# A change to a kernel

A Trainium2 kernel in raw Bass. Each change is traced through the code before it is run; then its result is given, and at the end why.

## The inputs

From the reference program:

~~~python
D_MODEL = 1024
BATCH = 1
SEQ = 512
DEPTH = 2
D_ATTN = 512
ATTN_HEADS = 4
ATTN_QK_DIM = 64
ATTN_V_DIM = 128
Q_BLOCK = 128
REL_BUCKETS = 32
REL_MAX_DISTANCE = 128
SUBLN_EPS = 1e-5
D_HYENA = 512
HYENA_ORDER = 2
HYENA_SHORT_CONV = 3
N_DIRS = 2
FILTER_BANDS = 16
FILTER_EMB = 2 * FILTER_BANDS + 1
FILTER_WIDTH = 64
FAST_DECAY_PCT = 0.3
SLOW_DECAY_PCT = 1.5
DECAY_TARGET = 1e-2
NORM_EPS = 1e-6
FILTER_CH = N_DIRS * HYENA_ORDER * D_HYENA
W_IN_COLS = 4 * D_ATTN + 4 * D_HYENA + 2 * D_MODEL
GDN_HEADS = 4
GDN_DK = 128
GDN_DV = 128
GDN_CHUNK = 64
CONV_K = 4
MLA_HEADS = 8
MLA_Q_LORA = 384
MLA_KV_LORA = 256
MLA_NOPE = 128
MLA_ROPE = 64
MLA_DV = 128
ROPE_THETA = 10000.0
LRU_WIDTH = 512
LRU_BLOCKS = 8
LRU_BW = LRU_WIDTH // LRU_BLOCKS
RG_C = 8.0
RMS_EPS = 1e-6
L2_EPS = 1e-6
GDN_WIDTH = GDN_HEADS * GDN_DV
MLA_WIDTH = MLA_HEADS * MLA_DV
MIX_WIDTH = GDN_WIDTH + MLA_WIDTH + LRU_WIDTH
MLA_QK = MLA_NOPE + MLA_ROPE
IN_WIDTH = sum(IN_SPLITS)
def setup_inputs(seed=0):
    out = dict(first_inputs(seed))
    for name, value in second_inputs(seed + 1).items():
        if name != "x":
            out[name + "_2"] = value
    return out
def setup_inputs(seed=0):
    import zlib
    import numpy as np
    out = dict(_drawn_inputs(seed))
    spreads = {}
    factors = {'conv_b': 6.359,
     'flt_b1': 3.507,
     'flt_b2': 2.712,
     'flt_freq': 8.0,
     'norm_gain_2': 8.0,
     'gdn_out_norm_2': 8.0,
     'mla_q_norm_2': 8.0,
     'mla_kv_norm_2': 8.0,
     'lru_conv_b_2': 4.9,
     'lru_b_r_2': 27.911,
     'lru_b_i_2': 8.0,
     'final_norm_2': 26.775}
    for name, (base, spread) in spreads.items():
        noise = np.random.default_rng([zlib.crc32(name.encode()), seed]).standard_normal(out[name].shape)
        drawn = base * np.exp(spread * noise) if base else spread * noise
        out[name] = __import__('jax').numpy.asarray(drawn.astype(out[name].dtype))
    for name, factor in factors.items():
        out[name] = (out[name] * factor).astype(out[name].dtype)
    return out
~~~

## The kernel

This version passes the check below. Parts that the changes do not touch are left out, as marked.

~~~python
import math
from contextlib import ExitStack
import numpy as np
import concourse.bass as bass
from concourse import mybir
P = 128
S = 512
D = 1024
KB = 1024
BASE = 16512
F32 = mybir.dt.float32
F32R = mybir.dt.float32r
# ... lines 13 to 32 left out
class Lane:
# ... lines 34 to 46 left out
    def op(self, fn, *a, w=(), sig=True, **kw):
        self.wait(*w)
        if sig:
            self.sem.n += 1
            self.q.append((fn, a, kw, self.sem.handle, 1))
            return (self.sem, self.sem.n)
        self.q.append((fn, a, kw, None, 0))
        return None
    def dma(self, dst, src, sem, w=()):
        self.wait(*w)
        sem.n += 16
        self.q.append((self.eng.dma_start, (dst, src), {}, sem.handle, 16))
        return (sem, sem.n)
# ... lines 60 to 68 left out
        self.free = list(range(len(items)))
    def take(self):
        i = self.free.pop(0)
        return i, self.items[i], self.rel[i]
# ... lines 73 to 75 left out
class Banks:
    def __init__(self, k, ids):
        self.k = k
        self.ids = list(ids)
    def take(self):
        b = next(b for b in self.k.bank_free if b in self.ids)
        self.k.bank_free.remove(b)
        return b, self.k.bank[b], self.k.bank_rel[b]
    def any(self):
        return any(b in self.ids for b in self.k.bank_free)
    def give(self, b, *toks):
        self.k.bank_free.append(b)
        self.k.bank_rel[b] = toks
# ... lines 89 to 93 left out
class Core:
    def __init__(self, nc, ctx, ins, out, dbg):
        self.nc = nc
        self.ctx = ctx
        self.ins = ins
# ... lines 99 to 105 left out
        self.sp = Lane(nc.sync, self.sem())
        self.outs = []
        self.names = []
        self.nn = 0
        self.bank = [ctx.enter_context(nc.psum_tensor(f"ps{i}", [P, 512], F32)) for i in range(8)]
        self.bank_rel = [() for _ in range(8)]
        self.bank_free = list(range(8))
# ... lines 113 to 121 left out
    def dram(self, name, shape, dt=F32):
        return self.nc.dram_tensor(name, shape, dt, kind="Internal").ap()
    def dump(self, name, ap, w, f32=None):
        if self.dbg is None or (self.dbg != "all" and name not in self.dbg):
            return
        shape = [int(x) for x in ap.shape]
        o = self.nc.dram_tensor("dbg_" + name, shape, F32, kind="ExternalOutput").ap()
        src = ap if f32 is None else f32
        self.names.append("dbg_" + name)
        self.outs.append(self.sp.dma(o, src, self.sem(), w=w))
class Weights:
    NRAW = 3
# ... lines 134 to 137 left out
        self.raw = [k.at(raw_kb + 4 * i, [1024]) for i in range(self.NRAW)]
        self.spl = [k.at(spl_kb + 8 * i, [2, 1024], F32R) for i in range(self.NSPL)]
        self.free = [(i, ()) for i in range(self.NSPL)]
# ... lines 141 to 157 left out
        self.free = [f for f in self.free if f[0] < self.NSPL]
# ... lines 159 to 165 left out
    def _load(self):
        i = len(self.loaded)
        w = self.split[i - self.NRAW] if i >= self.NRAW else ()
        self.loaded.append(self.k.sp.dma(self.raw[i % self.NRAW][:, :], self.src[i], self.dsem[i % self.NRAW], w=w))
# ... lines 170 to 173 left out
        for _ in self._parts():
            pass
    def _parts(self):
        k = self.k
        i = len(self.split)
        p, free = f = self.room()
        self.free.remove(f)
        raw, spl = self.raw[i % self.NRAW], self.spl[p]
# ... lines 182 to 221 left out
def mm3(k, ps, lhs, rhs, first, last, w=(), sig=None):
    k.pe.wait(*w)
    mm = k.nc.tensor.matmul
    k.pe.op(mm, ps, lhs[0], rhs[0], start=first, stop=False, sig=False)
    k.pe.op(mm, ps, lhs[0], rhs[1], start=False, stop=False, sig=False)
    return k.pe.op(mm, ps, lhs[1], rhs[0], start=False, stop=last, sig=last if sig is None else sig)
# ... lines 228 to 235 left out
class Filler:
# ... lines 237 to 243 left out
    def later(self, g):
        self.lights.append(g)
        return g
# ... lines 247 to 255 left out
    def light(self, n=1.5):
        self.due += n
        while self.due >= 1 and (self.urgent or self.lights):
            q = self.lights if self.urgent and self.lights and self.odd else self.urgent or self.lights
            self.odd = not self.odd
            try:
                next(q[0])
                self.due -= 1
            except StopIteration:
                q.pop(0)
                continue
            if q is self.urgent and len(q) > 1:
                q[0:2] = q[1::-1]
        if not self.urgent and not self.lights:
            self.due = 0.0
# ... lines 271 to 282 left out
    def mix(self, n, rate):
        self.owed += n
        while self.owed > 0 and self.gens:
            self.step()
            self.light(rate)
# ... lines 288 to 297 left out
def split2(k, dst, src, w, scale=None):
    nc = k.nc
    if scale is None:
        a = k.act.op(nc.scalar.copy, dst[0], src, w=w)
        d = k.dve.op(nc.vector.tensor_tensor, dst[1], src, dst[0].bitcast(F32), ALU.subtract, w=[w, a])
    else:
        a = k.act.op(nc.scalar.activation, dst[0], src, ACT.Copy, scale=scale, w=w)
        d = k.dve.op(nc.vector.scalar_tensor_tensor, dst[1], src, scale, dst[0].bitcast(F32), ALU.mult, ALU.subtract,
                     w=[w, a])
    return a, d
# ... lines 308 to 318 left out
class Norm:
# ... lines 320 to 322 left out
        self.xs = Slots([k.at(kb_xs + 4 * i, [1024]) for i in range(2)])
        self.ss = k.at(kb_small, [8])
        self.toks = []
    def scale(self, t, x, w, gain, gw=()):
        k, nc = self.k, self.k.nc
        i, xs, free = self.xs.take()
# ... lines 329 to 333 left out
    def turn(self, state, banks, hfree=()):
        k = self.k
        t, i, xs, s = state
        out = []
        for half in range(2):
# ... lines 339 to 364 left out
        b, bank, bfree = fb.take()
# ... lines 366 to 389 left out
def split_table(k, tab, j, stage, w):
    nc = k.nc
    hi, lo = (tab[:, q, 1024 * j:1024 * j + 1024] for q in range(2))
# ... lines 393 to 401 left out
def filter_mlp(k, m):
# ... lines 403 to 406 left out
    tok2 = k.sp.dma(m.w23[:, :], k.ins["fw23"], ld2)
    yield
    prev = None
# ... lines 410 to 414 left out
    for layer in range(3):
        mt = k.pe.op(nc.tensor.matmul, m.bank[:, :], w, x, start=True, stop=True, w=[tok, prev])
        yield
        t = k.dve.op(ts, y[:, :], m.bank[:, :], v[:, layer:layer + 1], v[:, 3:4], ALU.add, ALU.mult, w=[mt, prev])
        m.bank_free = t
# ... lines 420 to 429 left out
        prev = k.act.op(nc.scalar.activation, m.a[:, :], r[:, :], ACT.Sin, w=[t, mt])
        x = m.a[:, :]
        w = (m.w2 if layer == 0 else m.w3)[:, :]
# ... lines 433 to 462 stand in the diff
    r0 = 64 * l
    steps = [(o, half) for o in range(2) for half in range(2)]
    ptoks, sums = {}, {}
    def tap(n, lt):
        o, half = steps[n]
        fill.until(lambda: f.banks.any() and f.dec.free)
        i, dec, dfree = f.dec.take()
        e = k.act.op(nc.scalar.activation, dec[:, :], f.delta[n % 2][:, :], ACT.Exp, scale=k.negt[:, lt:lt + 1],
                     w=[f.da, dfree])
        f.delta_free[n % 2] = e
# ... lines 473 to 481 stand in the diff
            h = k.dve.op(st, hd[:, :], bank[:, :], FSCALE, dec[:, :], ALU.mult, ALU.mult, w=[mt, e, hfree])
            f.banks.give(b, h)
            yield
            if lt == 0:
# ... lines 486 to 490 left out
            a2 = k.dve.op(tt, pm[:, 256:512], hd[:, 0:256], hd[:, 256:512], ALU.subtract)
            f.hd.give(j, a1, a2)
            yield
            hi, lo = (f.pmr[:, q, lt, :] for q in range(2))
            free = f.pmr_free[lt // 2]
            a = k.act.op(nc.scalar.copy, hi, pm[:, :], w=[a1, a2, free])
            yield
            ad = k.dve.op(tt, lo, pm[:, :], hi.bitcast(F32), ALU.subtract, w=[a1, a2, a, free])
            f.dec.give(i, a, ad)
            ptoks[n, lt] = (a, ad)
            yield
        return rest()
    def spectra(n, e):
        banks = []
# ... lines 505 to 508 left out
        for x in range(2):
            if x:
                fill.finish(rest[n, e + 1])
            for kt, (b, bank, bfree) in enumerate(banks):
                for cs in range(2):
                    mt = mm3(k, bank[:, 256 * cs:256 * cs + 256], table(f.tab, e + cs, x, 128 * kt, 128 * kt + 128),
# ... lines 515 to 522 left out
    def combine(n, kt, mt):
        o, half = steps[n]
        banks = [sums.pop((n, e, kt)) for e in (0, 2)]
        def rest():
            (ba, A), (bb, B) = banks
            i, bs, ofree = f.bs.take()
            cp = k.act.op(nc.scalar.copy, bs[:, :], B[:, :], w=[mt, ofree])
# ... lines 530 to 532 left out
            for y, op in enumerate((ALU.add, ALU.subtract)):
                j, hs, sfree = f.hs.take()
                x = k.dve.op(tt, hs[:, :], A[:, :], bs[:, :], op, w=[mt, cp, sfree])
                t = k.sp.dma(k.H[l, o, half, kt][:, 512 * y:512 * y + 512], hs[:, :], f.hsem[j], w=[x])
                f.hs.give(j, t)
                out.append(t)
                if y:
                    f.bs.give(i, x)
# ... lines 541 to 544 left out
    def taps(n, lt, us):
        rest[n, lt] = fill.first(tap(n, lt))
        fill.mix(us, 3)
    rest = {}
    fill.mix(0.65, 3)
# ... lines 550 to 567 stand in the diff
        last = spectra(n, 2)
# ... lines 569 to 575 stand in the diff
def project_v(k, W, hT, htoks, banks, steps, out, more=lambda: None):
    units, left = {}, {u: sum(u in us for _, us in steps) for u in range(4)}
    bs = {}
    for t, us in steps:
        if t not in bs:
            bs[t] = banks.take()
        b, bank, bfree = bs[t]
        for u in us:
# ... lines 584 to 587 left out
            for c2 in range(2):
                c = 2 * u + c2
                m = mm3(k, bank[:, :], [hT[:, q, c, 128 * t:128 * t + 128] for q in range(2)],
                        [spl[:, q, 512 * c2:512 * c2 + 512] for q in range(2)], c == 0, c == 7,
                        w=[toks, bfree, htoks[t]], sig=c2 == 1)
# ... lines 593 to 598 left out
def v_copies(k, a, banks, out, w):
    for t, b, bank, m in out:
        e = k.act.op(k.nc.scalar.copy, a.v[:, t, :], bank[:, :], w=[m, w])
# ... lines 602 to 604 left out
def qk_jobs(k, fb, a):
    nc = k.nc
    def unit(j):
        def job(b, bank, t):
            def parts():
                dst = a.q if j < 4 else a.k
                free = a.free if j < 4 else a.k_free
                hi, lo = (dst[:, q, j % 4, :] for q in range(2))
# ... lines 613 to 626 left out
def lam_value(k, l, g):
    nc = k.nc
    d = k.sp.dma(g.lamv[:, :], bass.AP(k.ins["lam"].tensor, l * 256, [[0, 128], [1, 256]]), k.s_lam, w=[g.lam_free])
    m = None
    for i in range(2):
        m = k.dve.op(nc.vector.tensor_tensor_reduce, out=g.lamp[:, :], in0=g.lamv[:, 128 * i:128 * i + 64],
                     in1=g.lamv[:, 128 * i + 64:128 * i + 128], scale=1.0, scalar=0.0, op0=ALU.mult, op1=ALU.add,
                     accum_out=g.lams[:, i:i + 1], w=[d, g.lam_free, m])
    e = k.act.op(nc.scalar.activation, g.lams[:, 2:4], g.lams[:, 0:2], ACT.Exp, w=[m])
    t = k.dve.op(nc.vector.tensor_tensor, g.lams[:, 4:5], g.lams[:, 3:4], g.lams[:, 2:3], ALU.subtract, w=[e])
# ... lines 637 to 640 left out
def attention(k, l, a, g, fill, per):
    nc = k.nc
    tt, ts, st = nc.vector.tensor_tensor, nc.vector.tensor_scalar, nc.vector.scalar_tensor_tensor
    items = [(h, i) for h in range(4) for i in range(4)]
    state = {}
    qk = [a.qk_tok[h] + a.qk_tok[4 + h] for h in range(4)]
    def logits(n):
        h, i = items[n]
        if i == 0:
            g.T_use = g.T_tok[h]
# ... lines 651 to 661 stand in the diff
                         scale=1.0, scalar=-3e38, op0=ALU.add, op1=ALU.max, accum_out=s[:, c:c + 1],
                         w=[mt, efree, g.T_use, g.st_free[n % 4]])
            g.banks.give(b, m)
        neg = k.dve.op(ts, s[:, 2:4], s[:, 0:2], -1.0, None, ALU.mult, w=[m])
        for c in range(2):
            x = k.act.op(nc.scalar.activation, es[c][1][:, :], es[c][1][:, :], ACT.Exp, bias=s[:, 2 + c:3 + c],
                         accum_out=s[:, 4 + c:5 + c], w=[neg])
        state[n] = (es, s, x)
        a.qk_end = mt
# ... lines 671 to 684 left out
        b, bank, bfree = g.banks.take()
# ... lines 686 to 696 left out
        b, bank, bfree = g.ob
# ... lines 698 to 713 left out
        h, (b, bank, _), p = z
# ... lines 715 to 721 left out
        b, bank, bfree = g.banks.take()
# ... lines 723 to 766 left out
def project_uh(k, W, hT, htoks, fb, tb, fill, u, conv):
    nc = k.nc
    st = nc.vector.scalar_tensor_tensor
    def unit(j):
        def job(b, bank, t):
# ... lines 772 to 789 left out
            def turn():
# ... lines 791 to 795 left out
                def copied():
                    src = bank[:, :].rearrange("p (t n) -> p t n", t=4)
                    half, c = (j % 4) // 2, 128 * (j % 2)
                    if j < 4:
                        hi, lo = [u.hv[:, half, q, :, c:c + 128] for q in range(2)]
                        a = k.act.op(nc.scalar.copy, hi, src, w=[m, u.free])
                        yield
                        a = k.dve.op(nc.vector.tensor_tensor, lo, src, hi.bitcast(F32), ALU.subtract, w=[m, a, u.free])
                        u.hv_tok[half] += [a]
                    else:
                        a = k.act.op(nc.scalar.copy, u.hx1[:, half, :, c:c + 128], src, w=[m, u.free])
                        u.hx1_tok[half] += [a]
                    tb.give(b, a)
                    yield
                return 0.45, copied()
# ... lines 811 to 817 stand in the diff
    steps = [(o, half, kt) for o in range(2) for half in range(2) for kt in range(2)]
    st = {}
    inv = {}
    z_tok = {(0, h): [u.hv_tok[h]] * 4 for h in range(2)}
    def load(n):
        o, half, kt = steps[n]
        i, H, hfree = y.H.take()
        st[n] = [i, H, k.sp.dma(H[:, :], k.H[l, o, half, kt], y.hsem[i], w=[k.H_tok[(l, o, half, kt)], hfree])]
    def forward(n):
        o, half, kt = steps[n]
        banks = []
        for e in (0, 2):
            b, bank, bfree = y.fb.take()
            banks.append((b, bank))
            for cs in range(2):
                for x in range(2):
                    m = mm3(k, bank[:, 256 * cs:256 * cs + 256], table(y.tab, e + cs, x, 128 * kt, 128 * kt + 128),
                            [u.hv[:, half, q, e + x, :] for q in range(2)], x == 0, x == 1,
                            w=[bfree, z_tok[(o, half)][e + x], y.tab_tok])
        (ba, A), (bb, B) = banks
        i, bs, ofree = y.bs.take()
        cp = k.act.op(nc.scalar.copy, bs[:, :], B[:, :], w=[m, ofree])
# ... lines 840 to 842 left out
        s = k.dve.op(tt, U[:, 0:512], A[:, :], bs[:, :], ALU.add, w=[m, cp, ufree])
        s = k.dve.op(tt, U[:, 512:1024], A[:, :], bs[:, :], ALU.subtract)
# ... lines 845 to 872 left out
    def inverse(n):
        o, half, kt = steps[n]
# ... lines 875 to 877 left out
        bk = inv[half]
# ... lines 879 to 896 left out
    def gated(o, half, bk, m):
        if o == 0:
            toks = []
            for eo in range(2):
# ... lines 901 to 908 left out
                hi, lo = (u.hv[:, half, q, 2 * eo:2 * eo + 2, :] for q in range(2))
# ... lines 910 to 916 left out
        else:
            for x in range(2):
# ... lines 919 to 926 left out
                hi, lo = (y.yh[:, half, q, x, :] for q in range(2))
# ... lines 928 to 938 left out
    for _ in forward(0):
# ... lines 940 to 947 left out
        for _ in range(6):
# ... lines 949 to 963 left out
def z_jobs(k, fb, g, u, y, tmp):
    nc = k.nc
    tt, st = nc.vector.tensor_tensor, nc.vector.scalar_tensor_tensor
    def z(j):
        def job(b, bank, t):
            def gated():
# ... lines 970 to 975 left out
                if j < 4:
# ... lines 977 to 979 left out
                    hi, lo = (y.ya[:, q, j, :] for q in range(2))
# ... lines 981 to 1006 left out
def mix(k, W, hT, fb, pb, y, p, after):
    nc = k.nc
    tt, st = nc.vector.tensor_tensor, nc.vector.scalar_tensor_tensor
    for j in range(8):
        if j == 4:
            after()
        ths = list(y.th[j]) if j < 4 else []
        while len(ths) < 2:
            wt = W.get()
            b, bank, bfree = fb.take()
            t = fm_group(k, wt, hT, bank[:, :], [bfree])
            W.done(t)
            i, th, tfree = p.tmp.take()
            a = k.act.op(nc.scalar.activation, th[:, :], bank[:, :], ACT.Tanh, scale=0.5, w=[t, tfree, p.free])
            fb.give(b, a)
            ths.append((i, th, a))
        spl, toks = W.get()
        ss = []
        for c2 in range(2):
            b, bank, bfree = pb.take()
            for c in range(4):
                o = 512 * c2 + 128 * c
                rhs = [y.ya[:, q, c, :] for q in range(2)] if c2 == 0 else [y.yh[:, c // 2, q, c % 2, :] for q in range(2)]
                m = mm3(k, bank[:, :], [spl[:, q, o:o + 128] for q in range(2)], rhs, c == 0, c == 3,
                        w=[toks, bfree, y.ya_tok[c] if c2 == 0 else y.yh_tok[c]])
            i, th, a = ths[c2]
            s = k.dve.op(st, th[:, :], th[:, :], 1.0, bank[:, :], ALU.add, ALU.mult, w=[m, a])
            pb.give(b, s)
            ss.append(s)
        W.done(m)
        t0, t1 = ths[0][1], ths[1][1]
        s = k.dve.op(tt, t0[:, :], t0[:, :], t1[:, :], ALU.add, w=[ss])
        ad = split2(k, [p.m[q][:, j, :] for q in range(2)], t0[:, :], [s, p.free], scale=0.5)
        if j >= 4:
            p.tmp.give(ths[1][0], s)
            p.tmp.give(ths[0][0], ad)
        p.m_tok[j] = ad
def out_project(k, W, m, mtok, nk, tail, nxt):
    bk = Banks(k, range(8))
    bs = sorted((bk.take() for _ in range(8)), key=lambda b: b[0])
    nu = nk // 2 * 2
    for u in range(nu - 4):
        spl, toks = W.get(5)
        for t in range(4):
            b, bank, bfree = bs[2 * t + u % 2]
            for c2 in range(2):
                c = 2 * (u // 2) + c2
                x = mm3(k, bank[:, :], [m[q][:, c, 128 * t:128 * t + 128] for q in range(2)],
                        [spl[:, q, 512 * c2:512 * c2 + 512] for q in range(2)], c == 0, False, w=[toks, bfree, mtok[c]],
                        sig=c2 == 1)
        W.done(x)
    rows = lambda c, t: ([m[q][:, c, 128 * t:128 * t + 128] for q in range(2)], mtok[c])
    return last_units(k, W, nk - 4, rows, bs, tail, nxt)
def last_units(k, W, c0, rows, bs, tail, nxt):
    W.own = W.pos + 8
    W.ahead(7)
# ... lines 1063 to 1070 stand in the diff
            for c2 in range(2):
                c = c0 + 2 * (v // 2) + c2
# ... lines 1073 to 1083 stand in the diff
    tails[2][1]()
    tails[3][0]()
    if nxt:
        next(nxt)
    tails[3][1]()
    mark = k.mark()
    if nxt:
# ... lines 1091 to 1097 stand in the diff
    if bias is None:
        y = k.act.op(nc.scalar.activation, dst[:, :], bank[:, :], ACT.Copy, scale=cw[:, 3 * n + j:3 * n + j + 1], w=[t, w])
    else:
        y = k.act.op(nc.scalar.activation, dst[:, :], bank[:, :], ACT.Identity, bias=bias, scale=cw[:, 3 * n + j:3 * n + j + 1],
# ... lines 1102 to 1108 left out
def gdn_early(k, W, hT, htoks, banks, out):
    units = []
    for half in range(2):
        for i in range(4):
# ... lines 1113 to 1115 left out
            n = slice(256 * half, 256 * half + 256)
            for c in range(8):
                m = mm3(k, bank[:, n], [spl[:, q, 128 * c:128 * c + 128] for q in range(2)], [hT[:, q, c, n] for q in range(2)],
                        c == 0, c == 7, w=[toks, bfree, htoks[2 * half], htoks[2 * half + 1]], sig=c == 7)
# ... lines 1120 to 1124 left out
def project_gdn(k, W, hT, htoks, fb, early, c):
# ... lines 1126 to 1128 left out
    def unit():
        wt = W.get(1)
        b, bank, bfree = fb.take()
# ... lines 1132 to 1135 left out
    b, bank, t = early.pop(0)
# ... lines 1137 to 1158 left out
    before = None
# ... lines 1160 to 1165 left out
        b, bank, t = early.pop(0)
# ... lines 1167 to 1195 left out
        before = (n, i, u, i2, th, a)
# ... lines 1197 to 1212 left out
    tt, ts, st = nc.vector.tensor_tensor, nc.vector.tensor_scalar, nc.vector.scalar_tensor_tensor
# ... lines 1214 to 1216 left out
    bank = c.smbank
# ... lines 1218 to 1235 left out
def gdn_sums(k, c):
    nc = k.nc
    r = c.r
    bank = c.smbank
# ... lines 1240 to 1244 left out
    a3 = k.act.op(nc.scalar.activation, r["egl"], bank[:, 48:64], ACT.Exp)
# ... lines 1246 to 1248 left out
    k.bank_rel[6] = (a4, d)
# ... lines 1250 to 1265 left out
    tt, ts = nc.vector.tensor_tensor, nc.vector.tensor_scalar
# ... lines 1267 to 1285 left out
    tt = nc.vector.tensor_tensor
# ... lines 1287 to 1299 left out
def gdn_matrix(k, c, x):
    nc = k.nc
    tt, st = nc.vector.tensor_tensor, nc.vector.scalar_tensor_tensor
# ... lines 1303 to 1307 left out
    for i, (bank, f) in enumerate(((kk, f2), (kq, f3))):
# ... lines 1309 to 1313 left out
    for h in range(4):
        hs = slice(128 * h, 128 * h + 128)
        mt = k.dve.op(st, x.MT[:, hs], kk[:, hs], c.r["cm"][:, 4 * x.ch + h:4 * x.ch + h + 1], x.dI[:, hs], ALU.mult, ALU.mult,
                      w=[mk, x.dI_tok, c.norm_tok, x.free], sig=h == 3)
    c.banks.give(b2, mt)
    x.mt = mt
# ... lines 1320 to 1338 left out
    def half(t, o, h=None):
# ... lines 1340 to 1345 left out
def gdn_level_a(k, c, x, lv):
    nc = k.nc
    b, n, lo, hi, pv, p1 = level_views(lv)
    g, B1, w = c.banks.take()
# ... lines 1350 to 1356 left out
def gdn_level_b(k, c, x, lv):
    nc = k.nc
    b, n, lo, hi, pv, p1 = level_views(lv)
# ... lines 1360 to 1405 left out
def gdn_v(k, c, x):
# ... lines 1407 to 1409 left out
    for h in range(4):
        hs = slice(128 * h, 128 * h + 128)
        m = k.pe.op(nc.tensor.matmul, vb[:, hs], x.E[:, hs], x.MT[:, hs], start=True, stop=x.ch == 0, w=[x.e, x.vp, f],
                    sig=h == 3)
        if x.ch:
            m = k.pe.op(nc.tensor.matmul, vb[:, hs], c.wT[:, hs], c.S[:, hs], start=False, stop=True, w=[x.wn, c.S_tok],
                        sig=h == 3)
# ... lines 1417 to 1454 left out
    x.free = (mo, q)
# ... lines 1456 to 1476 left out
def gdn_pair(k, c, ga, gb, fill, last):
    A, B = c.x
# ... lines 1479 to 1559 left out
def lru_jobs(k, c, q, fb):
    nc = k.nc
    tt, st = nc.vector.tensor_tensor, nc.vector.scalar_tensor_tensor
# ... lines 1563 to 1577 left out
    def lx(j):
        def job(b, bank, t):
# ... lines 1580 to 1595 left out
            def squash(m):
                iu, u, _ = out
                for g in range(2):
                    b2, bank2, mt = m[g]
# ... lines 1600 to 1644 left out
    tt, ts = nc.vector.tensor_tensor, nc.vector.tensor_scalar
# ... lines 1646 to 1690 left out
    tt, st = nc.vector.tensor_tensor, nc.vector.scalar_tensor_tensor
# ... lines 1692 to 1702 left out
        b, bank, bfree = s.banks.take()
# ... lines 1704 to 1713 left out
    tt = nc.vector.tensor_tensor
# ... lines 1715 to 1723 left out
def swap_halves(k, dst, src, rows, w, sem):
    for r in range(0, rows, 32):
        t = k.sp.dma(dst[r:r + 32, :], src[(r ^ 32):(r ^ 32) + 32, :], sem, w=w)
    return t
def pair_projection(k, W, fb, fill, e, hp):
# ... lines 1729 to 1733 left out
        j, t, free = slots.take()
# ... lines 1735 to 1746 left out
    def rotated():
        i, xp, dm = pr.xp
        jp, qp, pfree = e.qp.take()
# ... lines 1750 to 1766 left out
        b, bank, bfree = fb.take()
# ... lines 1768 to 1775 left out
    b, bank, m = yield from product(spl, toks, 3, 0, 0)
# ... lines 1777 to 1779 left out
        b, bank, m = yield from product(spl, toks, 2, 384 + 256 * h, 3)
# ... lines 1781 to 1786 left out
        b, bank, m = yield from product(spl, toks, 3, 384 * h, 0)
# ... lines 1788 to 1795 left out
        b, bank, bfree = fb.take()
# ... lines 1797 to 1835 left out
def mla(k, c, e, fill, per):
    nc = k.nc
    tt, ts, st = nc.vector.tensor_tensor, nc.vector.tensor_scalar, nc.vector.scalar_tensor_tensor
    items = [(h, i) for h in range(8) for i in range(4)]
    state = {}
    scale = 192.0 ** -0.5
# ... lines 1842 to 1845 left out
        _, qn, qt = pr.q[h % 2]
        _, kn, kt = pr.k[h % 2]
        _, qp, pt = pr.qp
# ... lines 1849 to 1851 left out
        b, bank, bfree = e.banks.take()
# ... lines 1853 to 1879 left out
        b, bank, bfree = e.banks.take()
# ... lines 1881 to 1893 left out
        b, bank, bfree = e.ob
# ... lines 1895 to 1907 left out
    fill.owed = 0.0
# ... lines 1909 to 1935 left out
def out_unit(k, o, u, t):
    spl, toks = o.us[u]
    b, bank, bfree = o.bs[2 * t + u % 2]
    for c2 in range(2):
        i = 2 * (u // 2) + c2
        ms, mt = o.parts[i]
# ... lines 1942 to 1945 left out
    i, _, free = slots.take()
# ... lines 1947 to 1972 left out
        o.bs[b] = Banks(k, (min(set(k.bank_free)),)).take()
# ... lines 1974 to 1991 left out
def gain_row(k, dst, name, l, sem, w):
    return k.sp.dma(dst, bass.AP(k.ins[name].tensor, l * 1024, [[0, 128], [1, 1024]]), sem, w=w)
def setup(k):
# ... lines 1995 to 2001 left out
    k.mhalf = k.at(1.09375, [32])
    k.pool.op(nc.gpsimd.memset, k.mhalf[:, :], -0.5)
    k.smalls = 1.25
    k.s_tab = [k.sem() for _ in range(3)]
    k.s_wf, k.s_lam = (k.sem() for _ in range(2))
# ... lines 2007 to 2012 left out
def setup_loads(k):
    nc = k.nc
    s = k.sem()
    k.c_tok = k.sp.dma(k.head[:, :], k.ins["head"], s)
    for l in range(2):
        lam_init = 0.8 - 0.6 * math.exp(-0.3 * l)
        k.subln_tok = k.pool.op(nc.gpsimd.tensor_scalar, k.subln[:, l:l + 1], k.cols[:, 49 * l + 48:49 * l + 49],
                                1.0 - lam_init, None, ALU.mult, w=[k.c_tok])
# ... lines 2021 to 2026 stand in the diff
    s = k.sem()
# ... lines 2028 to 2034 stand in the diff
        a = k.act.op(nc.scalar.copy, sb[0:4, 512 * c:512 * c + 512], bank[0:4, :], w=[m])
        bk.give(b, a)
    k.oh_free = a
    k.bvec_tok = k.sp.dma(k.bvec, sb[0:4, :], s, w=[a])
    yield
def load_x(k, tiles, src, sems, w=()):
    return [k.sp.dma(tiles[:, t, :], src[t], sems[t], w=w) for t in range(4)]
def block1(k, W, stop):
    nc = k.nc
    tt, ts, st = nc.vector.tensor_tensor, nc.vector.tensor_scalar, nc.vector.scalar_tensor_tensor
    norm = Norm(k, 12, 148, k.smalls)
    gains = [k.at(4, [1024]), k.at(8, [1024])]
    gs = [k.sem(), k.sem()]
    xt = k.at(184, [4, 1024])
    xs = [k.sem() for _ in range(4)]
# ... lines 2050 to 2058 left out
    m.a3 = k.at(88, [2, 512], F32R)
    m.bank = k.bank[7]
    stages = [k.at(108 + 4 * i, [1024]) for i in range(3)]
    fill = Filler()
    banks = Banks(k, range(8))
    f = NS()
    f.tab = k.at(132, [2, 3072], F32R)
    f.wraw = k.at(156, [1024])
    f.wf = k.at(160, [2, 1024], F32R)
# ... lines 2068 to 2072 left out
    f.wraw_free = ()
    mlp = filter_mlp(k, m)
    xtok = [k.sp.dma(xt[:, 0, :], k.ins["x"][0], xs[0])]
    setup_loads(k)
    next(mlp)
    gt = gain_row(k, gains[1][:, :], "pre_norm", 0, gs[1], ())
    xtok.append(k.sp.dma(xt[:, 1, :], k.ins["x"][1], xs[1]))
    W.load_to(1)
    xtok += [k.sp.dma(xt[:, t, :], k.ins["x"][t], xs[t]) for t in range(2, 4)]
    next(mlp)
    W.ahead(0)
    for n in range(2):
        filter_loads(k, 0, n, f, ())
    dmas = [load_table(k, j, stages[j], ()) for j in range(3)]
    bias = bias_vector(k)
# ... lines 2088 to 2111 stand in the diff
    for l in range(2):
        mk0 = k.mark() if l == 0 else mkt + flat([k.x_tok])
        htoks = norm.toks[-4:]
# ... lines 2115 to 2118 left out
        a.free = mk0
        a.v_tok = []
        a.qk_tok = []
        fb = Banks(k, (0, 1))
# ... lines 2123 to 2126 left out
        f.bs = Slots([k.at(198, [512])])
        f.hs = Slots([k.at(200 + 2 * i, [512]) for i in range(3)])
        f.banks = Banks(k, (2, 3, 4, 5, 6, 7))
# ... lines 2130 to 2137 left out
        f.wf_free, f.wt = [mk0, mk0], [None, None]
        f.ready = fill.later(filter_prepare(k, l, 0, f))
        a.k_free = [a.free, a.tab_tok, back]
        fill.add(side_units(k, W, hT, htoks, fb, fill, qk_jobs(k, fb, a)))
        last = fill.later(splits())
        if l == 0:
            while len(fill.gens) > 1:
                fill.step()
                fill.light(3)
# ... lines 2147 to 2154 stand in the diff
        fill.later(v_copies(k, a, banks, vs, [a.free, k.oh_free, a.tab_tok, back]))
        fill.owed = 0.0
        mk0 = [mk0, f.a3_tok, back, a.tab_tok]
        f.pmr_free = [mk0, mk0]
        for r in (f.dec, f.hd, f.bs, f.hs):
            r.rel = [(mk0, k.bvec_tok) for _ in r.items]
        f.tab_tok = a.tab_tok
        filters(k, l, f, fill, PERS)
        fill.drain()
        mk1 = k.mark() + flat([f.hs.rel])
        if stop == "filters":
            for o in range(2):
                k.dump(f"q{l}", a.q[:, 0, :, :].bitcast(F32), [a.qk_tok])
                k.dump(f"k{l}", a.k[:, 0, :, :].bitcast(F32), [a.qk_tok])
                k.dump(f"v{l}", a.v[:, :, :], [a.v_tok])
                break
            return
        fb = Banks(k, (0, 1))
# ... lines 2173 to 2176 left out
        g.on = k.at(154, [4, 128])
# ... lines 2178 to 2184 left out
        g.banks = Banks(k, (2, 3, 4, 5, 6, 7))
# ... lines 2186 to 2210 left out
        u.free = mk1
# ... lines 2212 to 2236 left out
        tmp = Slots([k.at(204, [512])])
        tmp.rel = [(mk1,)]
        zh, za = z_jobs(k, fb, g, u, y, tmp)
        fill.add(project_uh(k, W, hT, htoks, Banks(k, (0, 1, 2)), g.banks, fill, u, k.cols[:, 49 * l:49 * l + 48]))
# ... lines 2241 to 2247 stand in the diff
        k.dump(f"oT{l}", g.oT[:, :, :], [g.oT_tok])
        k.dump(f"hv{l}", u.hv[:, :, 0, :, :].bitcast(F32), [u.hv_tok])
        k.dump(f"hx1{l}", u.hx1[:, :, :, :], [u.hx1_tok])
        k.dump(f"hx2{l}", u.hx2[:, :, :], [u.hx2_tok])
        if stop == "attention":
# ... lines 2253 to 2257 left out
        y.bs = Slots([k.at(200, [512])])
# ... lines 2259 to 2261 left out
        y.fb = Banks(k, (2, 3, 4))
        y.ib = Banks(k, (5, 6, 7))
        for r in (y.H, y.U, y.Q, y.Y, y.bs, y.z):
# ... lines 2265 to 2268 left out
        k.dump(f"ya{l}", y.ya[:, 0, :, :].bitcast(F32), [y.ya_tok])
        k.dump(f"yh{l}", y.yh[:, :, 0, :, :].bitcast(F32), [y.yh_tok])
        if stop == "hyena":
            return
        if l:
            k.cst, k.cols2 = k.at(2, [1536]), k.at(90, [172])
            e = k.sem()
            k.sp.dma(k.cst[:, 0:512], k.ins["cst2"][:, 0:512], e, w=[mk3])
            k.cst_early = k.sp.dma(k.cols2[:, :], k.ins["cols2"], e, w=[mk3])
        xtok = []
        def load_xt():
            xtok.extend(load_x(k, xt, k.ins["x"] if l == 0 else k.xd[0], xs, [mk3, k.x_tok, p.m_tok[3]]))
        pt = gain_row(k, gains[0][:, :], "post_norm", l, gs[0], [mk3])
        gt = gain_row(k, gains[1][:, :], "pre_norm" if l == 0 else "norm_gain", 1 if l == 0 else 0, gs[1], [mk3])
        p = NS()
        p.m = [k.at(92, [8, 512], F32R), k.at(132, [8, 512], F32R)]
        p.free = mk3
        p.m_tok = [None] * 8
        p.tmp = Slots([k.at(148 + 2 * i, [512]) for i in range(4)])
        mix(k, W, hT, fb, Banks(k, (2, 3)), y, p, load_xt)
# ... lines 2289 to 2294 left out
        k.dump(f"m{l}", p.m[0][:, :, :].bitcast(F32), [p.m_tok])
        norm.xs.rel = [(mk4,)] * 2
        pst = Slots([k.at(160 + 4 * i, [1024]) for i in range(2)])
        pst.rel = [(mk3,)] * 2
        pss = k.at(k.smalls + 0.375, [16])
        xout = []
        def tail(t, B0, B1, x, bb):
# ... lines 2302 to 2308 stand in the diff
            for i, B in enumerate((B0, B1)):
                d = k.dve.op(st, ps_[:, 512 * i:512 * i + 512], B[:, :], pss[:, 4 * t + 3:4 * t + 4],
                             gains[0][:, 512 * i:512 * i + 512], ALU.mult, ALU.mult, w=[q, pt, pfree])
                bb.give(bb.ids[i], d)
            d = k.dve.op(tt, xt[:, t, :], xt[:, t, :], ps_[:, :], ALU.add, w=[d, xtok[t]])
            pst.give(j, d)
            xout.append(k.sp.dma(k.xd[l][t], xt[:, t, :], xs[t], w=[d]))
            sc = []
            return (lambda: sc.append(norm.scale(t, xt[:, t, :], [d, gt], gains[1][:, :])),
                    lambda: norm.turn(sc[0], bb, hfree=mk4))
        if l == 0:
            f.wraw_free = [f.wraw_free, mk4]
# ... lines 2321 to 2325 left out
        n0 = len(norm.toks)
        if l == 0:
            vs = []
            nxt = project_v(k, W, norm.hT, Later(norm.toks, n0), banks, V_BY_TILE, vs)
        else:
            early = []
            nxt = gdn_early(k, W, norm.hT, Later(norm.toks, n0), Banks(k, range(6)), early)
        mkt = out_project(k, W, p.m, p.m_tok, 8, tail, nxt)
# ... lines 2334 to 2339 left out
def block2(k, W, norm, xt, gains, gs, xs, early, mkt, back, stop):
    nc = k.nc
    tt = nc.vector.tensor_tensor
# ... lines 2343 to 2345 left out
    ss = k.sem()
# ... lines 2347 to 2363 left out
    for l in range(2):
# ... lines 2365 to 2377 left out
        c.free, c.late = mk0, mkb
# ... lines 2379 to 2393 left out
        c.on = k.at(170, [512])
        c.S = k.at(138, [512])
        c.half = k.at(156, [512])
# ... lines 2397 to 2419 left out
        c.banks = Banks(k, (4, 5, 6, 2, 3))
# ... lines 2421 to 2423 left out
        k.bank_rel[7] = (c.ss_end,)
# ... lines 2425 to 2443 left out
        s.bank = k.bank[7]
        s.bank_free = k.bank_rel[7]
        s.v = k.at(89.375, [16])
        s.free = mk0
# ... lines 2448 to 2450 left out
        s.banks = Banks(k, (2, 3))
        fill = Filler()
# ... lines 2453 to 2469 left out
        for r0 in (0, 64):
# ... lines 2471 to 2476 left out
        for _ in range(8):
            fill.step()
        next(norms)
        for _ in range(8):
            fill.step()
        next(norms)
        for _ in range(3):
            fill.step()
            fill.light(4)
        for _ in norms:
# ... lines 2487 to 2494 left out
        k.bank_rel[7] = (s.bank_end,)
# ... lines 2496 to 2512 left out
        e.banks = Banks(k, (2, 3, 4, 5, 6, 7))
# ... lines 2514 to 2533 left out
        k.dump(f"mq{l}", e.mq[:, 0, :, :].bitcast(F32), [e.lat_tok])
        k.dump(f"kp{l}", e.kp[:, 0, :].bitcast(F32), [e.kp_tok])
# ... lines 2536 to 2540 left out
                side((mz if n[0] == "m" else gz)(i))
        w = NS()
        w.us, w.bs, w.parts, w.part = {}, {}, {}, {}
# ... lines 2544 to 2550 stand in the diff
            k.dump(f"mix{l}_{j}", mixed[:, j, :], [c.mix_tok])
        if stop == f"mla{l}":
            return
        xt = k.at(92, [4, 1024])
        xtok = load_x(k, xt, k.xd[1 + l], xs, [mk3, k.x_tok])
        gt = gain_row(k, gains[1][:, :], "norm_gain" if l == 0 else "final_norm", 1 if l == 0 else 0, gs[1], [mk3])
        norm.xs = Slots([k.at(108 + 4 * i, [1024]) for i in range(2)])
        norm.xs.rel = [(mk3,)] * 2
        for i in range(2):
# ... lines 2560 to 2569 stand in the diff
                sc = []
                return (lambda: sc.append(norm.scale(t, xt[:, t, :], [d, gt], gains[1][:, :])),
                        lambda: norm.turn(sc[0], bb, hfree=mk3))
            i, y, free = norm.xs.take()
            a = k.act.op(nc.scalar.activation, y[:, :], xt[:, t, :], ACT.Square, scale=1.0 / 32, accum_out=norm.ss[:, t:t + 1],
                         w=[d, free])
            p = rsqrt(k, norm.ss[:, 4 + t:5 + t], norm.ss[:, t:t + 1], 1e-6, [a])
            f = k.dve.op(nc.vector.scalar_tensor_tensor, y[:, :], xt[:, t, :], norm.ss[:, 4 + t:5 + t], gains[1][:, :],
                         ALU.mult, ALU.mult, w=[p, gt])
            x2 = k.sp.dma(k.out[t], y[:, :], xs[t], w=[f])
            norm.xs.give(i, x2)
            k.outs.append(x2)
            return lambda: None, lambda: None
        nxt = None
        if l == 0:
            early = []
            nxt = gdn_early(k, W, norm.hT, Later(norm.toks, len(norm.toks)), Banks(k, range(6)), early)
        mkt = out_project2(k, W, c, w, tail, nxt, (116, 124, 132) if l == 0 else ())
# ... lines 2588 to 2590 left out
        k.dump(f"y{l}", xt[:, :, :], [xout])
        if stop == f"layer{l + 2}":
            return
def program(nc, ins, out, total, stop=None, dbg=None):
    with ExitStack() as ctx:
        k = Core(nc, ctx, ins, out, dbg)
# ... lines 2597 to 2605 left out
        for t in k.outs:
            k.sp.wait(t)
# ... lines 2608 to 2755 left out
def kernel(**inputs):
# ... lines 2757 to 2760 left out
    ins = {n: nc.dram_tensor(n, a.shape, mybir.dt.from_np(a.dtype), kind="ExternalInput").ap() for n, a in arrays.items()}
# ... lines 2762 to 2765 left out
~~~

## The check

Each version is built for the chip and then run in the instruction-level simulator with its race detector on. The run must end, and the outputs must be finite and agree with the reference within bounds. A version can fail by a data race, a semaphore race, a deadlock, NaN or inf, wrong values, a read of memory that it has not written, or a refusal by the build. The simulator fills memory that was never written with NaN and refuses most reads of bytes that still belong to an earlier tile.

## Change 1, to the kernel above

~~~diff
--- before.py
+++ after.py
@@ -433,30 +433,35 @@
         tok = tok2
         yield
         yield
-    m.a3_tok = split2(k, [m.a3[:, 0, :], m.a3[:, 1, :]], m.a[:, :], [prev])
-    k.dump("a3", m.a[:, :], [prev])
+    m.a3_tok = []
+    for l, (h, o) in enumerate(((slice(0, 64), slice(64, 128)), (slice(64, 128), slice(0, 64)))):
+        a = k.act.op(nc.scalar.copy, m.a3[h, l, :], m.a[h, :], w=[prev])
+        d = k.dve.op(nc.vector.tensor_tensor, m.a3[o, l, :], m.a[h, :], m.a3[h, l, :].bitcast(F32), ALU.subtract, w=[prev, a])
+        m.a3_tok += [a, d]
 def filter_loads(k, l, n, f, w):
     o, half = n // 2, n % 2
     dl = k.sp.dma(f.delta[n % 2][:, :], bass.AP(k.ins["fdelta"].tensor, ((l * 2 + o) * 2 + half) * 512, [[0, 128], [1, 512]]),
                   k.s_fd[n % 2], w=[w, f.delta_free[n % 2]])
     bl = k.sp.dma(f.brow[n % 2][0:1, :], k.ins["fbias"][l, o, half], k.s_fb[n % 2], w=[w, f.brow_free[n % 2]])
     if half == 0:
-        f.wl = k.sp.dma(f.wraw[64 * l:64 * l + 64, :], k.ins["fwout"][l, o], k.s_wf, w=[w, f.wraw_free])
+        for r0 in (0, 64):
+            f.wl = k.sp.dma(f.wraw[r0:r0 + 64, :], k.ins["fwout"][l, o], k.s_wf, w=[w, f.wraw_free])
     f.in_tok[n] = dl, bl
 def filter_prepare(k, l, n, f):
     nc = k.nc
-    raw, hi, lo = (x[64 * l:64 * l + 64].rearrange("p (d c) -> p d c", d=2)[:, :, 256 * (n % 2):256 * (n % 2) + 256]
+    raw, hi, lo = (x.rearrange("p (d c) -> p d c", d=2)[:, :, 256 * (n % 2):256 * (n % 2) + 256]
                    for x in (f.wraw[:, :], f.wf[:, 0, :], f.wf[:, 1, :]))
+    r = slice(64 * l, 64 * l + 64)
     a = k.act.op(nc.scalar.copy, hi, raw, w=[f.wl, f.wf_free[n % 2]])
     yield
-    d = k.dve.op(nc.vector.tensor_tensor, lo, raw, hi.bitcast(F32), ALU.subtract, w=[f.wl, a, f.wf_free[n % 2]])
+    d = k.dve.op(nc.vector.tensor_tensor, lo[r], raw[r], hi[r].bitcast(F32), ALU.subtract, w=[f.wl, a, f.wf_free[n % 2]])
     f.wt[n % 2] = (a, d)
     f.wraw_free = (a, d)
     yield
     delta = f.delta[n % 2]
     f.da = k.act.op(nc.scalar.activation, delta[:, :], delta[:, :], ACT.Abs, w=[f.in_tok[n][0]])
     yield
-PERS = (1.95, 1.95, 3.9, 0.65)
+PERS = (5.2, 1.3, 2.6)
 def filters(k, l, f, fill, pers):
     nc = k.nc
     st, tt = nc.vector.scalar_tensor_tensor, nc.vector.tensor_tensor
@@ -473,9 +478,10 @@
         b, bank, bfree = f.banks.take()
         for d in range(2):
             c = 512 * d + 256 * half
-            mt = mm3(k, bank[:, 256 * d:256 * d + 256],
-                     [f.a3[r0:r0 + 64, q, 128 * lt:128 * lt + 128] for q in range(2)],
-                     [f.wf[r0:r0 + 64, q, c:c + 256] for q in range(2)], True, True, w=[f.wt[half], f.a3_tok, bfree])
+            ps, lags = bank[:, 256 * d:256 * d + 256], slice(128 * lt, 128 * lt + 128)
+            k.pe.op(nc.tensor.matmul, ps, f.a3[:, l, lags], f.wf[:, 0, c:c + 256], start=True, stop=False,
+                    w=[f.wt[half], f.a3_tok, bfree], sig=False)
+            mt = k.pe.op(nc.tensor.matmul, ps, f.a3[r0:r0 + 64, l, lags], f.wf[r0:r0 + 64, 1, c:c + 256], start=False, stop=True)
         f.wf_free[half] = (mt,)
         def rest():
             j, hd, hfree = f.hd.take()
@@ -550,18 +556,19 @@
     for n in range(4):
         if n == 0:
             fill.finish(f.ready)
-            taps(n, 0, 2.6)
-            taps(n, 1, 2.6)
+            taps(n, 0, 0)
+            taps(n, 1, 5.2)
+        taps(n, 2, 0)
+        taps(n, 3, 0)
         if n < 3:
             ready = fill.first(filter_prepare(k, l, n + 1, f))
-        taps(n, 2, pers[1])
-        taps(n, 3, 0)
-        fill.mix(pers[2], 3)
+        fill.mix(pers[0], 3)
         fill.finish(rest[n, 0])
         spectra(n, 0)
         if n < 3:
             fill.finish(ready)
-            taps(n + 1, 0, pers[3])
+            taps(n + 1, 0, 0)
+            taps(n + 1, 1, pers[1])
         else:
             fill.mix(2.6, 3)
         fill.finish(rest[n, 2])
@@ -569,7 +576,7 @@
         if n < 2:
             filter_loads(k, l, n + 2, f, ())
         if n < 3:
-            taps(n + 1, 1, pers[0])
+            fill.mix(pers[2], 3)
     fill.finish(last)
 V_BY_UNIT = [(t, [u]) for u in range(4) for t in range(4)]
 V_BY_TILE = [(0, [0, 1, 2]), (1, [0, 1, 2]), (2, [0, 1, 2]), (0, [3]), (1, [3]), (2, [3]), (3, [0, 1, 2, 3])]
@@ -651,11 +658,14 @@
         es = []
         T = g.T[h % 2]
         s = g.st[:, 8 * (n % 4):8 * (n % 4) + 8]
+        bs = [g.banks.take() for _ in range(2)]
+        for v, (x, y) in enumerate(((0, 0), (0, 1), (1, 0))):
+            for c in range(2):
+                r = slice(64 * c, 64 * c + 64)
+                mt = k.pe.op(nc.tensor.matmul, bs[c][1][:, :], a.q[r, x, h, 128 * i:128 * i + 128], a.k[r, y, h, :],
+                             start=v == 0, stop=v == 2, w=[bs[c][2], qk[h]], sig=v == 2)
         for c in range(2):
-            b, bank, bfree = g.banks.take()
-            r = slice(64 * c, 64 * c + 64)
-            mt = mm3(k, bank[:, :], [a.q[r, q, h, 128 * i:128 * i + 128] for q in range(2)],
-                     [a.k[r, q, h, :] for q in range(2)], True, True, w=[bfree, qk[h]])
+            b, bank, bfree = bs[c]
             j, e, efree = g.e.take()
             es.append((j, e))
             m = k.dve.op(nc.vector.tensor_tensor_reduce, out=e[:, :], in0=bank[:, :], in1=ap3(T, 0, 128, 511 + 128 * i, [[-1, 512]]),
@@ -811,7 +821,7 @@
             return convolved(), turn if j < 8 else None
         return job
     yield from side_units(k, W, hT, htoks, fb, fill, [unit(j) for j in range(12)])
-HYENA_PER = (7.8, 7.8, 7.8, 7.8, 7.8, 7.8, 6.5, 6.5, 5.2)
+HYENA_PER = (7.8, 7.8, 7.8, 7.8, 7.8, 7.8, 7.8, 7.8, 7.8)
 def hyena(k, l, u, y, fill):
     nc = k.nc
     tt = nc.vector.tensor_tensor
@@ -1063,8 +1073,9 @@
     us = [W.get(1) for _ in range(4)]
     tails = []
     for t in range(4):
-        for v in range(4):
-            if v == 2 and t >= 2:
+        ends = [None] * 4
+        for n, v in enumerate((0, 1, 2, 3) if t < 3 else (0, 2, 1, 3)):
+            if n == 2 and t >= 2:
                 tails[t - 2][1]()
             spl, toks = us[v]
             b, bank, bfree = bs[2 * t + v % 2]
@@ -1073,11 +1084,13 @@
                 lhs, mtok = rows(c, t)
                 x = mm3(k, bank[:, :], lhs, [spl[:, q, 512 * c2:512 * c2 + 512] for q in range(2)], c == 0, c == c0 + 3,
                         w=[toks, bfree, mtok], sig=c2 == 1)
-            if t == 3:
+            ends[v] = x
+        if t == 3:
+            for x in ends:
                 W.done(x)
         if t:
             tails[t - 1][0]()
-        tails.append(tail(t, bs[2 * t][1], bs[2 * t + 1][1], x, Banks(k, [bs[2 * t][0], bs[2 * t + 1][0]])))
+        tails.append(tail(t, bs[2 * t][1], bs[2 * t + 1][1], ends[2:], Banks(k, [bs[2 * t][0], bs[2 * t + 1][0]])))
     if nxt:
         W.ahead(5)
         next(nxt)
@@ -1091,7 +1104,7 @@
         for _ in nxt:
             pass
     return mark
-PER = (2.6, 0.65, 1.3, 2.6)
+PER = (2.6, 0.65, 1.95, 2.6)
 def conv4(k, dst, bank, cw, j, n, t, w, bias=None):
     nc = k.nc
     st = nc.vector.scalar_tensor_tensor
@@ -2021,6 +2034,7 @@
     for lane in (k.pe, k.act, k.dve):
         lane.wait(k.c_tok)
     k.act.wait(k.subln_tok)
+PRO = (4, 2, 2, 2, 2, 4)
 def bias_vector(k):
     nc = k.nc
     oh, rb, sb = k.at(124, [1024]), k.at(120, [4]), k.at(200, [1024])
@@ -2028,7 +2042,7 @@
     k.sp.dma(oh[0:32, :], k.ins["onehot"], s)
     t = k.sp.dma(rb[0:32, :], k.ins["rel_bias"], s)
     yield
-    bk = Banks(k, (0, 1))
+    bk = Banks(k, (6, 7))
     for c in range(2):
         b, bank, free = bk.take()
         m = k.pe.op(nc.tensor.matmul, bank[0:4, :], rb[0:32, :], oh[0:32, 512 * c:512 * c + 512], start=True, stop=True, w=[t, free])
@@ -2088,24 +2102,27 @@
     next(bias)
     nb = Banks(k, (0, 1, 6))
     norm.xs = Slots([k.at(92 + 4 * i, [1024]) for i in range(4)])
+    fill.later(mlp)
+    fill.light(PRO[0])
     sc = [norm.scale(t, xt[:, t, :], [xtok[t]], gains[1][:, :], gt) for t in range(2)]
     vs = []
     fill.add(project_v(k, W, norm.hT, norm.toks, Banks(k, (2, 3, 4, 5)), V_BY_UNIT, vs, lambda: fill.first(W.pieces(3))))
-    fill.later(mlp)
-    fill.light(1)
+    fill.light(PRO[1])
     norm.turn(sc[0], nb)
+    fill.light(PRO[2])
     W.ahead(1)
     norm.turn(sc[1], nb)
+    fill.light(PRO[3])
     fill.step()
     for t in (2, 3):
         sc.append(norm.scale(t, xt[:, t, :], [xtok[t]], gains[1][:, :], gt))
     fill.step()
     norm.turn(sc[2], nb)
-    fill.light(2)
+    fill.light(PRO[4])
     fill.step()
     W.ahead(2)
     norm.turn(sc[3], nb)
-    fill.light(6)
+    fill.light(PRO[5])
     norm.xs = Slots([k.at(148 + 4 * i, [1024]) for i in range(2)])
     hT = norm.hT
     back = ()
@@ -2147,8 +2164,8 @@
             while mlp in fill.lights:
                 fill.step()
                 fill.light(2)
+            k.bank_rel[7] = (m.bank_free,)
             next(bias)
-            k.bank_rel[7] = (m.bank_free,)
             f.a3 = m.a3
             f.a3_tok = m.a3_tok
         fill.finish(last)
@@ -2241,7 +2258,7 @@
         places = [k.at((160 if i < 4 else 176) + 2 * i, [512]) for i in range(8)]
         gates = gate_jobs(k, fb, u, y, places)
         fill.add(side_units(k, W, hT, htoks, fb, fill, zh + za + gates))
-        attention(k, l, a, g, fill, 4.2)
+        attention(k, l, a, g, fill, 3.9)
         fill.finish()
         mk2 = k.mark()
         y.ya_free = [mk2, y.tab_tok]
@@ -2302,7 +2319,7 @@
             j, ps_, pfree = pst.take()
             for i, B in enumerate((B0, B1)):
                 e = k.act.op(nc.scalar.activation, ps_[:, 512 * i:512 * i + 512], B[:, :], ACT.Square, scale=1.0 / 32,
-                             accum_out=pss[:, 4 * t + i:4 * t + i + 1], w=[x, pfree])
+                             accum_out=pss[:, 4 * t + i:4 * t + i + 1], w=[x[i], pfree])
             q = k.pool.op(nc.gpsimd.tensor_tensor, pss[:, 4 * t + 2:4 * t + 3], pss[:, 4 * t:4 * t + 1],
                           pss[:, 4 * t + 1:4 * t + 2], ALU.add, w=[e])
             q = rsqrt(k, pss[:, 4 * t + 3:4 * t + 4], pss[:, 4 * t + 2:4 * t + 3], 1e-6, [q])
@@ -2544,7 +2561,7 @@
         w.ms, w.ms_free = [None] * 8, [()] * 8
         fill.gens.insert(-1, out_first(k, c, e, w, fill))
         fill.add(out_start(k, W, pb, c, e, w, fill))
-        mla(k, c, e, fill, 2.6)
+        mla(k, c, e, fill, 2.4)
         fill.drain()
         mk3 = k.mark()
         for j in range(16):
@@ -2560,10 +2577,31 @@
             w.ms[6 + i] = k.at(148 + 4 * i, [2, 512], F32R)
             w.ms_free[6 + i] = mk3
         xout = []
+        def last_tail(x, banks):
+            ss = norm.ss
+            i, y, free = norm.xs.take()
+            for n, B in enumerate(banks):
+                h = slice(512 * n, 512 * n + 512)
+                d = k.dve.op(tt, xt[:, 3, h], xt[:, 3, h], B[:, :], ALU.add, w=[x[n], xtok[3]])
+                a = k.act.op(nc.scalar.activation, y[:, h], xt[:, 3, h], ACT.Square, scale=1.0 / 32, accum_out=ss[:, n:n + 1],
+                             w=[d, free])
+                if n == 0:
+                    p = k.pool.op(nc.gpsimd.tensor_scalar, ss[:, 3:4], ss[:, 0:1], 1e-6, None, ALU.add, w=[a])
+            p = k.pool.op(nc.gpsimd.tensor_tensor, ss[:, 3:4], ss[:, 3:4], ss[:, 1:2], ALU.add, w=[p, a])
+            p = k.pool.op(nc.gpsimd.tensor_tensor, ss[:, 7:8], ss[:, 3:4], k.mhalf[:, 0:1], ALU.pow, w=[p])
+            for n in range(2):
+                h = slice(512 * n, 512 * n + 512)
+                f = k.dve.op(nc.vector.scalar_tensor_tensor, y[:, h], xt[:, 3, h], ss[:, 7:8], gains[1][:, h], ALU.mult, ALU.mult,
+                             w=[p, gt])
+                x2 = k.sp.dma(k.out[3][:, h], y[:, h], xs[3], w=[f])
+            k.outs.append(x2)
+            return lambda: None, lambda: None
         def tail(t, B0, B1, x, bb):
+            if l and t == 3:
+                return last_tail(x, (B0, B1))
             for i, B in enumerate((B0, B1)):
                 d = k.dve.op(tt, xt[:, t, 512 * i:512 * i + 512], xt[:, t, 512 * i:512 * i + 512], B[:, :], ALU.add,
-                             w=[x, xtok[t]])
+                             w=[x[i], xtok[t]])
                 bb.give(bb.ids[i], d)
             if l == 0:
                 xout.append(k.sp.dma(k.xd[2][t], xt[:, t, :], xs[t], w=[d]))
~~~

### Trace

1. Hunks in order.
   - `filter_mlp`: `m.a3` becomes, per layer l, hi on half h and lo on the other half o. `m.a3_tok` becomes a list.
   - `filter_loads`: two DMAs on `k.s_wf` into both halves of `f.wraw`.
   - `filter_prepare`: hi on 128 rows, lo on layer rows only.
   - `PERS`: three values.
   - `tap`: two matmuls instead of three.
   - `filters`: order of taps.
   - `logits`: two banks taken together, six matmuls interleaved.
   - `HYENA_PER`, `PER`, attention 3.9, mla 2.4: pacing only.
   - `last_units`: order 0,2,1,3 for t=3, `ends`, late `W.done`.
   - `PRO`; `bias_vector` on banks 6 and 7; `fill.later(mlp)` earlier; `bank_rel[7]` set earlier.
   - Tails take `x[i]`; new `last_tail`.

2. `a3` contents. For l=0, h is rows 0–63 and o rows 64–127; for l=1 they swap. So `a3[:,0]` is hi below and lo above, `a3[:,1]` lo below and hi above; all 128 rows of both planes are written. `m.a[h,:]` for both halves is what the old 128-row split read. The subtract reads `m.a[h]` and `a3[h,l]`, both starting in the same quadrant, so the DVE two-quadrant hang in the Trainium skill is not met; only its output starts elsewhere, and that model treats output and input quadrants separately. It waits `[prev, a]`, and all four tokens enter `m.a3_tok`.

3. `tap` algebra, l=1, r0=64. Matmul one: rows 64–127 give hi·whi, rows 0–63 give lo·whi, if `wf[:,0]` holds the same layer's weights in both halves. Matmul two: `a3[64:128,1]` (hi) times `wf[64:128,1]` (lo). The sum is the three products of `mm3`. For l=0 the halves swap, same result. `start=True` on d=1 clears the bank's bits, but d=0's group is already finished, and its data stays. The 64-row matmul shares row groups with the 128-row one, so this is not a pair of disjoint row tiles.

4. Are both halves of `wraw` loaded before hi is copied? The loop writes rows 0 and 64 from `fwout[l,o]`, `s_wf` goes up by 32, and `f.wl` is the last token, the full total. No partial value is waited on, so the shared-semaphore hazard does not apply. The next load (n+2=2) waits `f.wraw_free`, the (a,d) of `filter_prepare(1)`, finished by `fill.finish(ready)` before `filter_loads`. lo is written on `r` only and read on `r0:r0+64` only. `wf_free[half]=(mt,)` is the second matmul, and MATMULs complete in order, so it covers the first.

5. Does the new tap order break `pmr`, `delta` or `wf` reuse? n=0: taps 0–3, then prepare(1), spectra(0,0), taps (1,0),(1,1), spectra(0,2). Taps (1,0),(1,1) overwrite pmr pair 0, read by spectra(0,0), traced earlier; `free = f.pmr_free[lt // 2]` is fetched inside `rest`. Taps (1,2),(1,3) follow spectra(0,2). `filter_loads(2)` writes `delta[0]` behind `delta_free[0]`, set by tap (0,3). Middle trip n=2: prepare(3) writes wf half 1 after taps of n=1 have set `wf_free[1]`. n=3: no prepare, `mix(2.6)`. Only `pers[0..2]` are indexed.

6. Bank count in `filters`: six. spectra(n,0) keeps two, two taps may keep two, spectra(n,2) needs two: exactly six. Taps guard with `fill.until(... f.banks.any() and f.dec.free)`. The guard at lines 505–508 and the number of `hd` slots are left out, so nothing further is settled there.

7. `logits`. Order: v=0 c=0, v=0 c=1, …, v=2 c=1. Pairs (0,0),(0,1),(1,0) match `mm3`; start at v=0 and stop at v=2 per bank. Rows 0–63 and 64–127 are different row tiles; do they share a bank? No, `bs[0]` and `bs[1]` are distinct, so no collision. `mt` is c=1's last, issued after c=0's last; in-order completion covers both DVE reads. Each bank's release is waited on through `bs[c][2]`. One more bank is held than before, out of six shared with `g.ob` and `project_uh`; that peak depends on left-out lines.

8. `last_units`, t=3: v=0 and 2 fill bank 6, v=1 and 3 fill bank 7. Each bank sees c0,c0+1 then c0+2,c0+3, so start/stop flags still fall first and last. `ends[2:]` holds bank A's final token (v=2) and bank B's (v=3), also for t<3. Each `x` comes from c2=1, so none is None. Four `W.done` calls follow, in unit order, and no `W.get` lies between.

9. Block 1 `tail`: activation i waits `x[i]`. The Pool add waits e for i=1 only; ACT is strict FIFO and the count includes i=0. The DVE reads of both banks then wait q, covering both matmul ends. The caller in `out_project2` is left out; nothing printed contradicts it using `last_units`.

10. `last_tail`. ACT writes `ss[:,0]` and `ss[:,1]`, which t=0 and t=1 used: can Pool's rsqrt still be reading them? ACT waits d, a DVE op behind f of t=0 and t=1, and those waited `p`. Ordered. `ss[:,3]` and `ss[:,7]` go through Pool waits [a], [p,a], [p]. `mhalf` is set to -0.5, 1120 to 1248 bytes, below `smalls` at 1280. f overwrites the squares in `y` after p, which follows both ACT ops. y's slot waits t=1's output DMA. Two DMAs on `xs[3]` total 32, and `k.outs` takes the last count. The banks are not given back, but this is the last tile of the last layer.

11. `bias_vector` on 6,7. Bank 7 belongs to the MLP; is it read late? `while mlp in fill.lights` drains it, `k.bank_rel[7] = (m.bank_free,)` now precedes `next(bias)`, and `m.bank_free` is the DVE's last read of the bank. One bank suffices, as each `give` precedes the next `take`. Starting `mlp` earlier changes only emission order: every wait names an already issued token, so no cycle forms.

12. No fault is found on the printed lines. The riskiest new access is the 128-row read of `f.a3` and `f.wf[:,0]`, closed by the `for r0 in (0, 64)` load with the full count and the o-half subtract. Remaining doubt lies in slot and bank counts left out. The forecast is a pass.

Verdict before the run: it passes the check (chance of passing: 80 in 100).

### Result

The version passed the check.

## Why change 1 passed

A near version failed with a semaphore race:

~~~text
SemaphoreRace: SP (I-20373) waits for semaphore $129 s30 >= 144, which can be met by SP (I-20366) (incremented it to 144) and also by SP (I-20368) (incremented it to 160): on hardware the wait may pass after either.
~~~

From that version to this one:

~~~diff
--- before.py
+++ after.py
@@ -462,5 +462,5 @@
     f.da = k.act.op(nc.scalar.activation, delta[:, :], delta[:, :], ACT.Abs, w=[f.in_tok[n][0]])
     yield
-PERS = (1.95, 1.95, 3.9, 0.65)
+PERS = (5.2, 1.3, 2.6)
 def filters(k, l, f, fill, pers):
     nc = k.nc
@@ -557,16 +557,17 @@
         if n == 0:
             fill.finish(f.ready)
-            taps(n, 0, 2.6)
-            taps(n, 1, 2.6)
+            taps(n, 0, 0)
+            taps(n, 1, 5.2)
+        taps(n, 2, 0)
+        taps(n, 3, 0)
         if n < 3:
             ready = fill.first(filter_prepare(k, l, n + 1, f))
-        taps(n, 2, pers[1])
-        taps(n, 3, 0)
-        fill.mix(pers[2], 3)
+        fill.mix(pers[0], 3)
         fill.finish(rest[n, 0])
         spectra(n, 0)
         if n < 3:
             fill.finish(ready)
-            taps(n + 1, 0, pers[3])
+            taps(n + 1, 0, 0)
+            taps(n + 1, 1, pers[1])
         else:
             fill.mix(2.6, 3)
@@ -576,5 +577,5 @@
             filter_loads(k, l, n + 2, f, ())
         if n < 3:
-            taps(n + 1, 1, pers[0])
+            fill.mix(pers[2], 3)
     fill.finish(last)
 V_BY_UNIT = [(t, [u]) for u in range(4) for t in range(4)]
@@ -2593,5 +2594,6 @@
                 f = k.dve.op(nc.vector.scalar_tensor_tensor, y[:, h], xt[:, 3, h], ss[:, 7:8], gains[1][:, h], ALU.mult, ALU.mult,
                              w=[p, gt])
-                k.outs.append(k.sp.dma(k.out[3][:, h], y[:, h], xs[3], w=[f]))
+                x2 = k.sp.dma(k.out[3][:, h], y[:, h], xs[3], w=[f])
+            k.outs.append(x2)
             return lambda: None, lambda: None
         def tail(t, B0, B1, x, bb):
~~~

The easiest place to break is the end of `last_tail`. Its two half-row output DMAs run on one semaphore, `xs[3]`, with nothing ordering their completion. `Lane.dma` adds 16 per call and returns the running total, and `program` waits with `for t in k.outs: k.sp.wait(t)`.

The near version appended both tokens (`k.outs.append(k.sp.dma(...))`). SP therefore waited for the first DMA's total while the second was already issued. The message states it: a wait for >= 144, met by the increment to 144 and also by the one to 160. It does not name the buffers, but the printed code issues eight DMAs on `xs[3]` before the pair, 128 in all, so the two `k.out[3][:, h]` stores bring it to 144 and 160.

This version keeps `x2` and runs `k.outs.append(x2)` once after the loop, so only the full total, 160, is waited on. Only both increments together reach it.

The deciding rule comes from the message. The Trainium skill's page on DMA gives the ground: with two DMAs in flight on one semaphore, the second's early engine completions can fill the first's count.

The doubled load in `filter_loads` follows the same pattern: `f.wl` keeps only the second token on `k.s_wf`.

In the near version a wait for the second total would follow the first, so early passing of the first looks harmless on a chip; not run.

The trace in hindsight. The forecast was right. Step 10 decided it: "Two DMAs on `xs[3]` total 32, and `k.outs` takes the last count." The recount agrees: 144 - 16 = 128 before the pair, 160 after it, so 32. Step 4 closes the twin case on `s_wf`, also 32. Step 6 on the `spectra` guard and the `hd` slots, step 7 on the bank peak, and step 9 on the caller in `out_project2` rested on left-out lines. The pass settles those doubts for the simulator, and settles nothing about the chip.

To carry over. When a change splits one DMA into several on the same semaphore, check that every wait, including those gathered in an end-of-program list, uses only the total after the last of them, unless each DMA that the wait does not count is ordered after the wait or after the increments it counts.
